# A change to a kernel

A Trainium2 kernel in raw Bass. Each change is traced through the code before it is run; then its result is given, and at the end why.

## The inputs

From the reference program:

~~~python
D_MODEL = 2048
BATCH = 1
SEQ = 128
DEPTH = 2
DEC_BATCH = 1
DEC_SEQ = 128
PAST_LEN = 128
GRID_W = 64
HEAD_DIM = 64
BLK = 128
A_HEADS = 8
A_KV_HEADS = 2
A_GROUP = A_HEADS // A_KV_HEADS
WIN = 128
DIFF_HEADS = 4
DIFF_V_DIM = 2 * HEAD_DIM
NA_HEADS = 8
NA_ROWS = 8
NA_COLS = 16
F_GROUPS = 4
F_GROUP_W = 128
N_BRANCH = 4
BR_W = A_HEADS * HEAD_DIM
IN_W = A_HEADS * HEAD_DIM + 2 * A_KV_HEADS * HEAD_DIM + 2 * DIFF_HEADS * 2 * HEAD_DIM + DIFF_HEADS * DIFF_V_DIM + 3 * NA_HEADS * HEAD_DIM + F_GROUPS * F_GROUP_W
N_GROUPS = 4
EXP_PER_GROUP = 4
N_EXPERTS = N_GROUPS * EXP_PER_GROUP
TOP_K = 2
D_EXPERT = 256
ROPE_BASE = 10000.0
EPS = 1e-6
NEG = -1e30
kernel_name = 'hybrid_diffusion_prefix_trunk_step'
F32 = jnp.float32
_drawn_inputs = setup_inputs
def setup_inputs(seed: int = 0) -> dict:
    key = jax.random.key(seed)
    ks = iter(jax.random.split(key, 40))
    def nrm(shape, scale=1.0):
        return jax.random.normal(next(ks), shape, F32) * scale
    D = D_MODEL
    return {
        'x_prompt': nrm((BATCH, SEQ, D)),
        'x_sample': nrm((DEC_BATCH, DEC_SEQ, D)),
        'cache_attn_k': nrm((DEC_BATCH, DEPTH, PAST_LEN, A_KV_HEADS, HEAD_DIM)),
        'cache_attn_v': nrm((DEC_BATCH, DEPTH, PAST_LEN, A_KV_HEADS, HEAD_DIM)),
        'cache_diff_k': nrm((DEC_BATCH, DEPTH, PAST_LEN, DIFF_HEADS, 2, HEAD_DIM)),
        'cache_diff_v': nrm((DEC_BATCH, DEPTH, PAST_LEN, DIFF_HEADS, DIFF_V_DIM)),
        'cache_na_k': nrm((DEC_BATCH, DEPTH, PAST_LEN, NA_HEADS, HEAD_DIM)),
        'cache_na_v': nrm((DEC_BATCH, DEPTH, PAST_LEN, NA_HEADS, HEAD_DIM)),
        'c': nrm((DEC_BATCH, D)),
        'c_ctx': nrm((D,)),
        'w_mod': nrm((DEPTH, D, 6 * D), D ** -0.5),
        'b_mod': nrm((DEPTH, 6 * D), 0.01),
        'norm1_g': 1.0 + nrm((DEPTH, D), 0.05),
        'w_in': nrm((DEPTH, D, IN_W), D ** -0.5),
        'attn_sink': nrm((DEPTH, A_HEADS)),
        'diff_lambda': nrm((DEPTH, 4, HEAD_DIM), 0.1),
        'diff_sub_g': 1.0 + nrm((DEPTH, DIFF_V_DIM), 0.05),
        'na_rpb': nrm((DEPTH, NA_HEADS, 2 * NA_ROWS - 1, 2 * NA_COLS - 1), 0.1),
        'w_branch': nrm((DEPTH, N_BRANCH, BR_W, D), BR_W ** -0.5),
        'w_gate': nrm((DEPTH, D, N_BRANCH * D), D ** -0.5),
        'b_gate': nrm((DEPTH, N_BRANCH * D), 0.01),
        'w_out': nrm((DEPTH, D, D), D ** -0.5),
        'norm2_g': 1.0 + nrm((DEPTH, D), 0.05),
        'w_router_group': nrm((DEPTH, D, N_GROUPS), D ** -0.5),
        'b_router_group': nrm((DEPTH, N_GROUPS), 0.01),
        'w_router_expert': nrm((DEPTH, D, N_EXPERTS), D ** -0.5),
        'b_router_expert': nrm((DEPTH, N_EXPERTS), 0.01),
        'w_exp_gate': nrm((DEPTH, N_EXPERTS, D, D_EXPERT), D ** -0.5),
        'w_exp_up': nrm((DEPTH, N_EXPERTS, D, D_EXPERT), D ** -0.5),
        'w_exp_down': nrm((DEPTH, N_EXPERTS, D_EXPERT, D), D_EXPERT ** -0.5),
        'final_g': 1.0 + nrm((D,), 0.05),
    }
def setup_inputs(seed=0):
    import zlib
    import numpy as np
    out = dict(_drawn_inputs(seed))
    spreads = {}
    factors = {'b_gate': 3.48,
     'b_router_group': 3.093,
     'attn_sink': 8.0,
     'na_rpb': 2.879,
     'b_router_expert': 3.01}
    for name, (base, spread) in spreads.items():
        noise = np.random.default_rng([zlib.crc32(name.encode()), seed]).standard_normal(out[name].shape)
        drawn = base * np.exp(spread * noise) if base else spread * noise
        out[name] = __import__('jax').numpy.asarray(drawn.astype(out[name].dtype))
    for name, factor in factors.items():
        out[name] = (out[name] * factor).astype(out[name].dtype)
    return out
~~~

## The kernel

This version passes the check below. Parts that the changes do not touch are left out, as marked.

~~~python
import math
from contextlib import ExitStack
import numpy as np
import concourse.bass as bass
from concourse import mybir
F32 = mybir.dt.float32
F32R = mybir.dt.float32r
U32 = mybir.dt.uint32
I32 = mybir.dt.int32
ALU = mybir.AluOpType
ACT = mybir.ActivationFunctionType
AX = mybir.AxisListType
P = 128
TILES = 2
PROMPT, SAMPLE = 0, 1
COLS = 512
KB = 4
# ... lines 18 to 20 left out
HALF = 2
HALVES = KB // HALF
HD = 64
# ... lines 24 to 27 left out
def need(engine, semaphore, count):
    if not (isinstance(count, int) and count <= 0):
        engine.wait_ge(semaphore, count)
class Cursor:
    def __init__(self):
        self.at = {}
        self.loop = None
        self.first = False
    def next(self, name):
        k = self.at.get(name, 0)
        self.at[name] = k + 1
        if self.loop is None:
            return k
        register, first, start, rates = self.loop
        return (register - first) * rates.get(name, 0) + k
    def done(self, name):
        k = self.next(name)
        self.at[name] -= 1
        return k
    def parity(self, name, slots):
        return self.at.get(name, 0) % slots
    def rounds(self, engine, count, body, left_out=None):
        start = dict(self.at)
        self.first = True
        body(0)
        self.first = False
        rates = {n: k - start.get(n, 0) for n, k in self.at.items()}
        for n, k in (left_out or {}).items():
            self.at.setdefault(n, 0)
            rates[n] = rates.get(n, 0) + k
        start = dict(self.at)
        if count == 1:
            return
        with engine.Fori(1, count) as i:
            self.loop = (i, 1, start, rates)
            body(i)
            self.loop = None
        for n, k in start.items():
            if self.at[n] != k:
                assert self.at[n] - k == rates[n]
                self.at[n] = k + rates[n] * (count - 1)
def shape_constants():
# ... lines 70 to 84 left out
    pick = np.zeros((P, 4, P), np.float32)
    for b in range(4):
        pick[b, b] = pick[32 + b, b] = 1.0
# ... lines 88 to 90 left out
    which = np.tile(np.arange(16, dtype=np.float32), (P, 1))
# ... lines 92 to 97 left out
    places, at = {}, 0
# ... lines 99 to 102 left out
def trunk(nc, io, places, sizes):
    D = io["x_prompt"].shape[2]
    DEPTH = io["attn_sink"].shape[0]
    NK = D // P
    NE, DE, IN_W = sizes
    NCH = D // COLS
    MODS = 6 * D // COLS
    UPC = NK // KB
    FIRST = 2 * D // COLS
    def mod_stage(l, stage):
        spans = {"fourier": [(l, MODS - 4, MODS - 3)], "attention": [(l, MODS - 3, MODS)]}
        if l + 1 < DEPTH:
            spans = {"fourier": [(l, MODS - 4, MODS - 2)], "attention": [(l, MODS - 2, MODS), (l + 1, 0, 4)],
                     "norm": [(l + 1, 4, FIRST)]}
        return [(m, c) for m, a, b in spans.get(stage, []) for c in range(a, b)]
# ... lines 118 to 135 left out
    with ExitStack() as ctx:
# ... lines 137 to 149 left out
        in_high = place("in_high", [P, NK, TILES, P], F32R)
        in_low = place("in_low", [P, NK, TILES, P], F32R)
        by_slot = place("by_slot", [P, NK, 2 * P], at=spot[0] - 32768)
        by_token_t = place("by_token_t", [P, NK, TILES, P], at=spot[0] - 16384)
# ... lines 154 to 158 left out
        proj = place("proj", [P, TILES, IN_W])
# ... lines 160 to 172 left out
        normed = place("normed", [P, TILES, D], at=region + 4 * NE * 4 * TILES * P - 16384)
# ... lines 174 to 182 left out
        full = place("full", [P, 2, COLS], at=full_at)
# ... lines 184 to 192 left out
        pick = place("pick", [36, 4, P], F32R)
        mod = place("mod", [P, 2, MODS * 4, 2])
        gains = place("gains", [P, 2 * DEPTH, NK])
        scale_t = place("scale_t", [P, NK, TILES])
# ... lines 197 to 217 left out
        sum_sq, rstd = small[:, 0:2], small[:, 2:4]
# ... lines 219 to 233 left out
        banks = [ctx.enter_context(nc.psum_tensor(f"bank{i}", [P, 512], F32)) for i in range(8)]
        turn_banks, mod_bank = banks[5:7], banks[7]
        back_banks = (turn_banks, (banks[4], mod_bank))
        def sem(name):
            return ctx.enter_context(nc.semaphore(name))
        raw_in = [sem(f"raw_in{i}") for i in range(RAW_SLOTS)]
        high_ready, unit_used = sem("high_ready"), sem("unit_used")
        low_ready = [sem(f"low_ready{i}") for i in range(RAW_SLOTS)]
        chunk_read, gate_ready = sem("chunk_read"), sem("gate_ready")
        mod_in = [sem(f"mod_in{i}") for i in range(MOD_SLOTS)]
        dense_in = [sem(f"dense_in{i}") for i in range(2)]
        dense_used, dense_summed, dense_stored = sem("dense_used"), sem("dense_summed"), sem("dense_stored")
        mod_used, mod_copied, mod_turned, mod_stored = sem("mod_used"), sem("mod_copied"), sem("mod_turned"), sem("mod_stored")
        hid_turned, hid_high_ready, hid_stored = sem("hid_turned"), sem("hid_high_ready"), sem("hid_stored")
        start_in, start_turned, cond_sig, cond_ready = sem("start_in"), sem("start_turned"), sem("cond_sig"), sem("cond_ready")
        pick_in, pick_ready, vectors_in = sem("pick_in"), sem("pick_ready"), sem("vectors_in")
# ... lines 250 to 255 stand in the diff
        hankel_ready = sem("hankel_ready")
        f_first, f_copied, f_second = sem("f_first"), sem("f_copied"), sem("f_second")
        qk_turned, qk_ready = sem("qk_turned"), sem("qk_ready")
        scored, top_ready, exp_ready, weights_ready = sem("scored"), sem("top_ready"), sem("exp_ready"), sem("weights_ready")
        p_turned, p_ready, pv_done, out_high, out_low = sem("p_turned"), sem("p_ready"), sem("pv_done"), sem("out_high"), sem("out_low")
        sub_squares, sub_mean, sub_root, sub_ready, sub_turned = sem("sub_squares"), sem("sub_mean"), sem("sub_root"), sem("sub_ready"), sem("sub_turned")
        row_summed, row_ready = sem("row_summed"), sem("row_ready")
        merged_turned, merged_high, merged_low = sem("merged_turned"), sem("merged_high"), sem("merged_low")
        routed, route_top, route_exp, comb_ready = sem("routed"), sem("route_top"), sem("route_exp"), sem("comb_ready")
        gate_diag_ready, mixer_diag_ready = sem("gate_diag_ready"), sem("mixer_diag_ready")
        final_in, final_scaled, out_stored, cache_stored = sem("final_in"), sem("final_scaled"), sem("out_stored"), sem("cache_stored")
        x_ready = sem("x_ready")
        numbers_in, keys_ready, keys_spread, sort_ready = sem("numbers_in"), sem("keys_ready"), sem("keys_spread"), sem("sort_ready")
        unsort_turned, unsort_ready, comb_sorted = sem("unsort_turned"), sem("unsort_ready"), sem("comb_sorted")
        back_turned, back_copied = sem("back_turned"), sem("back_copied")
        sort_summed, slots_high, slots_low = sem("sort_summed"), sem("slots_high"), sem("slots_low")
        slots_kept = sem("slots_kept")
        windows_ready, window_high, window_low = sem("windows_ready"), sem("window_high"), sem("window_low")
        out_sorted_high, out_back, added = sem("out_sorted_high"), sem("out_back"), sem("added")
# ... lines 275 to 303 left out
        def _(sp):
            at = Cursor()
            def load(src, width=COLS):
# ... lines 307 to 309 left out
                sp.dma_start(raw_w[:, slot, :, 0:width], src).then_inc(raw_in[slot], 16)
            def load_mod(l, c):
                for j in range(UPC):
                    slot = at.parity("mod_unit", MOD_SLOTS)
                    need(sp, mod_used, at.next("mod_unit") - MOD_SLOTS + 1)
                    sp.dma_start(mod_w[:, slot, :, :], unit("w_mod", (c + l * MODS) * UPC + j)).then_inc(mod_in[slot], 16)
# ... lines 316 to 324 left out
            sp.dma_start(normed[0:NK, 0, 0:P], io["c_ctx"].rearrange("(k p) -> k p", p=P)).then_inc(start_in, 16)
            sp.dma_start(normed[NK:2 * NK, 0, 0:P], io["c"].rearrange("a (k p) -> (a k) p", p=P)).then_inc(start_in, 16)
            for l in range(DEPTH):
                sp.dma_start(normed[0:MODS * 4, 0, (1 + l) * P:(2 + l) * P],
                             io["b_mod"][l].rearrange("(k p) -> k p", p=P)).then_inc(start_in, 16)
            for l in range(DEPTH):
                for i, n in enumerate(("norm1_g", "norm2_g")):
                    r = (2 * l + i) * NK
                    sp.dma_start(normed[r:r + NK, 0, 3 * P:4 * P],
# ... lines 334 to 342 stand in the diff
                sp.dma_start(sinks[:, l, :], io["attn_sink"][l:l + 1, :].broadcast_to([P, A_H])).then_inc(vectors_in, 16)
                sp.dma_start(router_b[:, l, 0:4], io["b_router_group"][l:l + 1, :].broadcast_to([P, 4])).then_inc(vectors_in, 16)
                sp.dma_start(router_b[:, l, 4:20], io["b_router_expert"][l:l + 1, :].broadcast_to([P, 16])).then_inc(vectors_in, 16)
            for l in range(DEPTH):
                def operands():
# ... lines 348 to 353 left out
                    sp.dma_start(lam_in[:, :, :], io["diff_lambda"][l:l + 1].broadcast_to([P, 4, HD])).then_inc(lam_in_s, 16)
# ... lines 355 to 377 left out
                def mixers():
# ... lines 379 to 381 left out
                    for name, a, n in (("new_attn_k", AK, 128), ("new_attn_v", AV, 128), ("new_diff_k", BK, 512),
                                       ("new_diff_v", BV, 512), ("new_na_k", CK, 512), ("new_na_v", CV, 512)):
                        dst = io[name][0, l]
                        dst = dst.rearrange("s h m d -> s (h m d)") if name == "new_diff_k" else dst.rearrange("s h d -> s (h d)")
# ... lines 386 to 456 left out
        def _(act):
            at = Cursor()
            def split_high(width=COLS):
                slot, part = at.parity("unit", RAW_SLOTS), at.parity("unit", SPLIT_SLOTS)
                u = at.next("unit")
                k = at.next(f"in{slot}")
                act.wait_ge(raw_in[slot], k * 16 + 16)
                for h in range(HALVES):
                    need(act, unit_used, (u - SPLIT_SLOTS) * HALVES + h + 1)
                    ks = slice(h * HALF, (h + 1) * HALF)
                    act.activation(high_w[:, part, ks, 0:width], raw_w[:, slot, ks, 0:width], ACT.Copy).then_inc(high_ready, 1)
            def split_early(half):
# ... lines 469 to 472 left out
                ks = slice(half * HALF, (half + 1) * HALF)
                act.activation(high_w[:, part, ks, :], raw_w[:, slot, ks, :], ACT.Copy).then_inc(high_ready, 1)
# ... lines 475 to 478 left out
                act.wait_ge(mod_used, mods_done.units)
            mods_done.units = UPC * FIRST
            def root_mean_square():
                for t in range(TILES):
                    act.activation(normed[:, t, :], x[:, t, :], ACT.Square, accum_out=sum_sq[:, t:t + 1]).then_inc(squares, 1)
# ... lines 484 to 506 stand in the diff
                    for t in range(TILES):
                        dst, src = proj[:, t, bass.ds(col, width)], banks[copy_proj.pair * 2 + t][:, 0:width]
                        if isinstance(col, int) and col == AQ:
                            dst = dst.rearrange("p (h a d) -> p a h d", a=2, d=HD)
                            src = src.rearrange("p (a h d) -> p a h d", a=2, d=HD)
                        copied = act.activation(dst, src, ACT.Copy)
                        if t == 0:
                            continue
                        copied.then_inc(chunk_read, 1)
                at.at["chunk"] = at.at.get("chunk", 0) - 1
# ... lines 517 to 530 stand in the diff
                split_high(IN_REST)
                copy_proj.pair = (l * LAYER_CHUNKS + 1) % 2
                copy_proj((IN_CHUNKS - 1) * COLS, COLS, 2)
                split_high(IN_REST)
                split_high(IN_REST)
                copy_proj.pair = l * LAYER_CHUNKS % 2
                copy_proj(IN_CHUNKS * COLS, IN_REST, 0)
                def out_copy(first, step, t, source, scale=1.0):
                    n = at.next("out")
                    dst = br_high[:, first:first + step * (source.shape[1] - 1) + 1:step, t, :]
                    act.activation(dst, source, ACT.Copy, scale=scale).then_inc(out_high, 1)
                for t in (SAMPLE, PROMPT):
                    n = at.next("fourier")
                    act.wait_ge(f_first, n + 1)
                    for g in range(2):
                        for part, scale in ((0, 1.0 / P), (1, -1.0 / P)):
                            src = banks[g][:, :].rearrange("p (g c n) -> p g c n", g=2, c=2)[:, :, part, :]
                            dst = e_buf[:, t, g * 512:(g + 1) * 512].rearrange("p (g c n) -> p g c n", g=2, c=2)[:, :, part, :]
# ... lines 549 to 554 left out
                def copy_qk(j):
# ... lines 556 to 558 left out
                    for i in range(TURNS[j]):
                        n = min(4, n_blocks(b, t) - 4 * i)
                        act.wait_ge(qk_turned, at.next("qk") + 1)
                        act.activation(qk_t[:, j % 2, 4 * i:4 * i + n, :],
                                       turn_banks[i % 2][:, 0:n * P].rearrange("p (k n) -> p k n", n=P), ACT.Copy,
                                       scale=HD ** -0.5 if i == 0 else 1.0).then_inc(qk_ready, 1)
                def exps(G):
# ... lines 566 to 572 left out
                    for r in range(4):
                        bank, c = score_row(G, r, t)
                        k = 4 * (G % 2) + r
                        done = act.activation(e_buf[:, G % 2, r * w:(r + 1) * w], bank[:, c:c + w], ACT.Exp,
                                              bias=neg_top[:, k:k + 1], accum_out=esum[:, k:k + 1])
# ... lines 578 to 643 left out
                def mixer_row_copy(i):
                    t, g = i // KB, i % KB
                    act.wait_ge(row_summed, 2 * ROWS * l + i + 1)
                    act.activation(mixer_row[:, t, g * COLS:(g + 1) * COLS], turn_banks[i % 2][:, :], ACT.Copy).then_inc(row_ready, 1)
                def merged_copies():
                    for t in range(TILES):
                        act.wait_ge(merged_turned, at.next("merged") + 1)
                        act.activation(merged_t_high[:, :, t, :], turn_banks[t][:, :].rearrange("p (k n) -> p k n", n=P), ACT.Copy).then_inc(merged_high, 1)
                def w_out_splits():
                    for m in range(NCH):
                        split_high()
                        at.next("chunk")
                at.rounds(act, NCH, gates, W_OUT_SLOTS | {"chunk": NCH, "merged": TILES})
                split_high()
                split_high()
                merged_copies()
                split_high()
                split_high()
                at.at["chunk"] += NCH
# ... lines 663 to 669 stand in the diff
                for i in range(2):
                    copy_back(i)
                act.wait_ge(route_top, 2 * l + 1)
                for t in range(TILES):
                    done = act.activation(route[:, t, 64:68], route[:, t, 0:4], ACT.Exp, bias=route[:, t, 41:42],
                                          accum_out=route[:, t, 42:43])
# ... lines 676 to 681 left out
                for q in range(NK // 2):
                    act.wait_ge(sort_summed, NK // 2 * l + q + 1)
                    src = banks[2 + q % 2][:, :].rearrange("p (k n) -> p k n", k=2)
                    act.activation(win_high[:, 2 * q:2 * q + 2, :], src[:, :, 0:P], ACT.Copy).then_inc(slots_high, 1)
                    act.activation(by_slot[:, 2 * q:2 * q + 2, :], src, ACT.Copy).then_inc(slots_kept, 1)
# ... lines 687 to 690 left out
                def unsort_copies():
                    act.wait_ge(unsort_turned, l + 1)
                    for h in range(2):
                        act.activation(unsort[:, 2 * h:2 * h + 2, :, :].rearrange("p g t n -> p (g t n)"), turn_banks[h][:, :], ACT.Copy).then_inc(unsort_ready, 1)
                    act.activation(unsort_rest[:, :, :].rearrange("p t n -> p (t n)"), mod_bank[:, 0:TILES * P], ACT.Copy).then_inc(unsort_ready, 1)
# ... lines 696 to 708 left out
                def window_piece(j, first):
                    at.next("window")
                    if first is not None:
                        act.wait_ge(unit_used, (at.done("unit") - UPC + 1) * HALVES)
                        ks = slice(j * KB, (j + 1) * KB)
# ... lines 714 to 772 left out
        def _(dve):
            at = Cursor()
            def split_low(width=COLS, beside=None):
                slot, part = at.parity("unit", RAW_SLOTS), at.parity("unit", SPLIT_SLOTS)
                u = at.next("unit")
                for h in range(HALVES):
                    dve.wait_ge(high_ready, u * HALVES + h + 1)
                    ks = slice(h * HALF, (h + 1) * HALF)
# ... lines 781 to 800 left out
            def split_early(half):
                slot, part, u = at.parity("unit", RAW_SLOTS), at.parity("unit", SPLIT_SLOTS), at.done("unit")
                dve.wait_ge(high_ready, u * HALVES + half + 1)
                ks = slice(half * HALF, (half + 1) * HALF)
                dve.tensor_tensor(low_w[:, part, ks, :], raw_w[:, slot, ks, :], high_w[:, part, ks, :].bitcast(F32),
                                  ALU.subtract).then_inc(low_ready[slot], 1)
                if half == HALVES - 1:
                    at.next("unit")
            def mod_copy():
                m = at.next("mod_copy")
                dve.wait_ge(mod_used, m * UPC + UPC)
                need(dve, mod_turned, m)
                dve.tensor_copy(mod_sums[:, :], mod_bank[:, :]).then_inc(mod_copied, 1)
            def mod_store(layer, c):
                m = at.next("mod_store")
                dve.wait_ge(mod_turned, m + 1)
                own = mod[:, layer, bass.ds(c * 4, 4), :]
                dve.tensor_tensor(own, own, mod_bank[:, 0:8].rearrange("p (k w) -> p k w", w=2), ALU.add).then_inc(mod_stored, 1)
            def mod_step(units):
                for unit in range(max(units, 1)):
                    if at.done("mod_store") < at.done("mod_copy"):
                        mod_store(*MOD_ORDER[at.done("mod_store")])
                    if units:
                        at.at["mod_unit"] = at.done("mod_unit") + 1
                    if at.done("mod_unit") // UPC > at.done("mod_copy"):
                        mod_copy()
            def root_mean_square():
                n = at.next("norm")
                dve.wait_ge(squares, 2 * n + 2)
                dve.tensor_scalar(sum_sq, sum_sq, 1.0 / D, EPS, ALU.mult, ALU.add)
# ... lines 831 to 849 stand in the diff
                for i in range(2 * KB):
                    t, g = i // KB, i % KB
                    n = at.next("norm_group")
                    dve.wait_ge(norm_turned, n + 1)
# ... lines 854 to 871 stand in the diff
            dve.tensor_copy(mod[:, :, :, :].rearrange("p l k w -> p (l k) w"),
                            mod_bank[:, 32:32 + DEPTH * MODS * 4].unsqueeze(2).broadcast_to([P, DEPTH * MODS * 4, 2]))
            dve.tensor_copy(gains[:, :, :].rearrange("p l k -> p (l k)"), mod_bank[:, 224:224 + 4 * NK])
            dve.tensor_tensor(cond[:, :, 0:2].rearrange("p k w -> p w k"),
# ... lines 876 to 891 stand in the diff
                        slot = at.parity("dense", 2)
                        def products(k):
                            dve.drain()
                            if k == 0:
                                dense_wait()
                            for w in range(2):
# ... lines 898 to 904 stand in the diff
                at.rounds(dve, IN_CHUNKS // 2, w_in_pair)
                for j in range(UPC):
                    split_low(IN_REST)
                at.next("chunk")
                dve.wait_ge(chunk_read, LAYER_CHUNKS * l + IN_CHUNKS + 1)
                cos, sin = (constant("rope")[:, i * 32:(i + 1) * 32].rearrange("p (x f) -> p x f", x=2) for i in range(2))
                for a, n in ((AQ, 10), (BQ, 16)):
                    pair = proj[:, SAMPLE, a:a + n * HD].rearrange("p (h x y f) -> p h x y f", x=2, y=2, f=HD // 4)
# ... lines 913 to 923 left out
                    dve.tensor_tensor(two, two, u, ALU.add).then_inc(roped, 1)
# ... lines 925 to 929 left out
                dve.tensor_reduce(lam_sum, quad[:, :, 0, :], AX.X, ALU.add).then_inc(lam_sum_ready, 1)
                dve.wait_ge(hankel_in, 64 * (l + 1))
                dve.tensor_tensor(hankel[:, :, :], hankel[:, :, :], mask.unsqueeze(1).broadcast_to([P, C_H, P]), ALU.add).then_inc(hankel_ready, 1)
# ... lines 933 to 1013 left out
                def merge(pair, b, n, after):
# ... lines 1015 to 1020 left out
                    cols = bass.ds(n * COLS, COLS)
                    for t in range(TILES):
                        dst = merged[:, t, :] if b == 0 else prod[:, t, :]
# ... lines 1024 to 1031 left out
                def add_to_x(m, after):
# ... lines 1033 to 1036 left out
                    cols = slice(m * COLS, (m + 1) * COLS)
# ... lines 1038 to 1062 left out
                def gates(n):
                    r = at.next("bg")
                    for b in range(4):
                        later = b or not at.first
                        for j in range(UPC):
# ... lines 1068 to 1077 left out
                            if b == 0 and j == 1:
                                dve.wait_ge(bg_high, r + 1)
                                dve.tensor_tensor(bg_split[32:36, :], bg_raw[32:36, :], bg_split[32:36, :].bitcast(F32), ALU.subtract).then_inc(bg_ready, 1)
# ... lines 1081 to 1101 left out
                add_to_x(0, 2)
                split_low()
                add_to_x(1, 2)
                add_to_x(2, 1)
                add_to_x(3, 0)
                gate_mod_store(1, NCH - 1)
# ... lines 1108 to 1114 stand in the diff
                    dve.tensor_tensor(route[:, :, a:a + n], logits[:, :, c:c + n],
                                      router_b[:, l, c:c + n].unsqueeze(1).broadcast_to([P, 2, n]), ALU.add)
                dve.drain()
                def best(cols):
                    for t in range(TILES):
                        dve.max(picked[:, t, :], route[:, t, cols])
# ... lines 1121 to 1126 left out
                dve.tensor_scalar(route[:, :, 41:42], picked[:, :, 0:1], -1.0, None, ALU.mult).then_inc(route_top, 1)
# ... lines 1128 to 1130 left out
                    dve.tensor_scalar(groups_of[:, t, 0:4], constant("which")[:, 0:4], route[:, t, 40:41], None, ALU.is_equal)
                    done = dve.tensor_scalar(groups_of[:, t, 4:9], constant("which")[:, 0:5], route[:, t, 40:41], None, ALU.is_gt)
# ... lines 1133 to 1154 left out
                before = earlier[:, 0:18].rearrange("p (t n) -> p t n", t=2)[:, :, 0:4]
# ... lines 1156 to 1184 left out
                    dve.tensor_scalar(comb[:, t, :], constant("which"), route[:, t, 44:45], route[:, t, 46:47], ALU.is_equal, ALU.mult)
                    dve.tensor_scalar(route[:, t, 48:64], constant("which"), route[:, t, 45:46], route[:, t, 47:48], ALU.is_equal, ALU.mult)
# ... lines 1187 to 1213 left out
                def hid_rest(e, bank):
                    dve.wait_ge(hid_high_ready, at.next("hid") + 1)
                    cols = bass.ds(e * 512, 512)
# ... lines 1217 to 1220 left out
                def window_piece(j, first):
                    n = at.next("window")
                    if first is not None:
                        dve.wait_ge(window_high, n + 1)
                        ks = slice(j * KB, (j + 1) * KB)
# ... lines 1226 to 1262 left out
                def add_back(n, out):
                    dve.drain()
                    dve.wait_ge(out_back, at.next("add_back") * GROUP_N + GROUP_N)
                    cols = bass.ds(n * COLS, COLS)
# ... lines 1267 to 1269 left out
                    dve.tensor_tensor(x[:, :, cols], x[:, :, cols], prod[:, :, :], ALU.add).then_inc(added, 1)
# ... lines 1271 to 1287 left out
                at.rounds(dve, NCH // 2, down_pair)
                sorted_rest((first_pair + 1) % 2)
                add_back(NCH - 1, back_banks[1])
            root_mean_square()
            dve.wait_ge(final_in, 16)
            for t in range(TILES):
                dve.scalar_tensor_tensor(x[:, t, :], x[:, t, :], rstd[:, t:t + 1], final_gain[:, :], ALU.mult, ALU.mult).then_inc(final_scaled, 1)
# ... lines 1295 to 1304 stand in the diff
                    for k in range(KB):
                        if k % HALF == 0:
                            pe.wait_ge(low_ready[slot], u * HALVES + k // HALF + 1)
                        kk = first_block + j * KB + k
                        for t in range(TILES):
                            out = banks[2 * pair + t][:, 0:width]
                            start = j == 0 and k == 0
                            stop = j == blocks // KB - 1 and k == KB - 1
                            pe.matmul(out, highs[:, kk, t, :], high_w[:, part, k, 0:width], start=start, stop=False)
                            pe.matmul(out, highs[:, kk, t, :], low_w[:, part, k, 0:width], start=False, stop=False)
                            done = pe.matmul(out, lows[:, kk, t, :], high_w[:, part, k, 0:width], start=False, stop=stop)
                        if k % HALF == HALF - 1:
                            done.then_inc(unit_used, 1)
                    if j == 2 and bias is not None:
                        bias(pair)
            def mod_units(units):
                for _ in range(units):
                    slot, j = at.parity("mod_unit", MOD_SLOTS), at.parity("mod_unit", UPC)
                    at.next("mod_unit")
                    if j == 0:
                        need(pe, mod_stored, at.next("mod_chunk"))
                    pe.wait_ge(mod_in[slot], at.next(f"mod_in{slot}") * 16 + 16)
                    for k in range(KB):
                        done = pe.matmul(mod_bank[32 * k:32 * k + 32, :], cond[:, j * KB + k, :], mod_w[:, slot, k, :],
                                         start=j == 0, stop=j == UPC - 1)
                    done.then_inc(mod_used, 1)
            def mod_turn():
                pe.wait_ge(mod_copied, at.next("mod_turn") + 1)
                for k in range(4):
                    done = pe.matmul(mod_bank[:, 2 * k:2 * k + 2], mod_sums[:, k * P:(k + 1) * P], fold, start=True, stop=True)
                done.then_inc(mod_turned, 1)
# ... lines 1336 to 1349 left out
                done.then_inc(dense_summed, 1)
            def turn(bank, col, src, width=P):
                return pe.transpose(bank[:, col:col + width], src, ident[0:src.shape[0], 0:src.shape[0]])
            def route_logits(i):
                t, g = i // KB, i % KB
# ... lines 1355 to 1361 stand in the diff
                    if g == 0:
                        pe.wait_ge(normed_ready, at.next("norm") + 1)
                    need(pe, norm_full, n - 1)
                    for k in range(KB):
# ... lines 1366 to 1395 stand in the diff
                at.at["dense_done"] = DENSE_LAYER * l + DENSE_IN
                pe.wait_ge(chunk_read, LAYER_CHUNKS * l + IN_CHUNKS + 1)
                for t in (SAMPLE, PROMPT):
                    n = at.next("fourier")
                    need(pe, f_copied, n)
                    for g in range(4):
                        done = pe.matmul(banks[g // 2][:, g % 2 * 256:g % 2 * 256 + 256],
                                         proj[:, t, FF + g * P:FF + (g + 1) * P], fourier, start=True, stop=True)
# ... lines 1404 to 1466 left out
                def values(G):
# ... lines 1468 to 1477 left out
                    for r in ((0, 2) if b == "B" else range(4)):
                        head = rows[r][3]
                        a, width = value_cols(b, head)
# ... lines 1481 to 1531 left out
                def gates(n):
                    for b in range(4):
# ... lines 1534 to 1537 left out
                        if b == 0 and not at.first:
                            pe.wait_ge(chunk_read, at.done("chunk") - 1)
# ... lines 1540 to 1548 left out
                        if b == 3:
                            dense_sums(mod_bank, gate_mod_acc, (1,), used)
                at.rounds(pe, NCH, gates, {n: k for n, k in W_OUT_SLOTS.items() if n[:2] != "in"} | {"chunk": NCH, "merged": TILES})
                pe.wait_ge(chunk_read, at.done("chunk"))
                turn_merged()
                w_out()
# ... lines 1555 to 1561 stand in the diff
                    need(pe, back_copied, 2 * KB * l + i - 1)
                    for k in range(KB):
                        done = turn(banks[i % 2], k * P, by_token_t[:, g * KB + k, t, :])
                    done.then_inc(back_turned, 1)
                for i in range(2):
                    turn_back(i)
# ... lines 1568 to 1577 left out
                mods = len(mod_stage(l, "turn back")) * UPC // (2 * KB)
# ... lines 1579 to 1586 left out
                for q in range(NK // 2):
                    need(pe, slots_low, NK // 2 * l + q - 1)
                    for k in range(2):
                        for t in range(TILES):
                            kk = 2 * q + k
# ... lines 1592 to 1633 left out
                def expert_chunk(turned_bank, piece, row, windows):
                    pair = at.parity("chunk", 2)
                    need(pe, chunk_read, at.next("chunk") - 1)
                    for j in range(UPC):
# ... lines 1638 to 1648 left out
                        for k in range(KB):
                            if k % HALF == 0:
                                pe.wait_ge(low_ready[slot], u * HALVES + k // HALF + 1)
                            kk = j * KB + k
                            high, low = high_w[:, part, k, :], low_w[:, part, k, :]
# ... lines 1654 to 1680 left out
                def down_units(pair, g, windows):
                    for unit in (2 * g, 2 * g + 1):
# ... lines 1683 to 1685 left out
                        for k in range(KB):
                            if k % HALF == 0:
                                pe.wait_ge(low_ready[slot], u * HALVES + k // HALF + 1)
                            kk = unit * KB + k
# ... lines 1690 to 1743 left out
def kernel(**inputs):
    import concourse.bacc as bacc
    from concourse.bass_utils import run_bass_kernel_spmd
    const, places, pick, numbers = shape_constants()
# ... lines 1748 to 1753 left out
    def units(name, w):
        k, n = w.shape[-2:]
        cols = min(COLS, n)
# ... lines 1757 to 1777 left out
    io = {n: nc.dram_tensor("in_" + n, a.shape, F32, kind="ExternalInput").ap() for n, a in arrays.items()}
    io |= {n: nc.dram_tensor("out_" + n, s, F32, kind="ExternalOutput").ap() for n, s in outs.items()}
# ... lines 1780 to 1782 left out
~~~

## The check

Each version is built for the chip and then run in the instruction-level simulator with its race detector on. The run must end, and the outputs must be finite and agree with the reference within bounds. A version can fail by a data race, a semaphore race, a deadlock, NaN or inf, wrong values, a read of memory that it has not written, or a refusal by the build. The simulator fills memory that was never written with NaN and refuses most reads of bytes that still belong to an earlier tile. The race detector takes semaphore waits and drains, with what follows from them, as order. Queue order serves between TensorE's matmuls and transposes, except in the row-tile case below; on another engine it does not order a compute instruction's write after an earlier compute instruction's read, whatever the distance. It also counts as data races, when nothing orders them, two engines on one PSUM bank and 32-partition quadrant, reads included; two matmuls from different row tiles of one tiling mode into one bank and quadrant; and two Pool instructions in which different Q7 cores both read or both write the same 16 partitions, the cores being counted from each operand's start partition. A wait on an engine's compute instruction covers its earlier compute instructions. Most reads of SBUF or PSUM bytes last written under another tensor's name are refused, padding included.

## Change 1, to the kernel above

~~~diff
--- before.py
+++ after.py
@@ -250,6 +250,7 @@
         bg_in, bg_clear, bg_high, bg_ready = sem("bg_in"), sem("bg_clear"), sem("bg_high"), sem("bg_ready")
         squares, mean_ready, root_ready, normed_ready = sem("squares"), sem("mean_ready"), sem("root_ready"), sem("normed_ready")
         norm_turned, norm_full, norm_high, norm_low = sem("norm_turned"), sem("norm_full"), sem("norm_high"), sem("norm_low")
+        quarter_scaled, quarter_turned, quarter_full, scales_ready = sem("quarter_scaled"), sem("quarter_turned"), sem("quarter_full"), sem("scales_ready")
         roped = sem("roped")
         cache_a_in, cache_bc_in, hankel_in, lam_in_s, router_in = sem("cache_a_in"), sem("cache_bc_in"), sem("hankel_in"), sem("lam_in_s"), sem("router_in")
         lam_sum_ready, lam_exp_ready = sem("lam_sum_ready"), sem("lam_exp_ready")
@@ -334,9 +335,9 @@
                                  io[n][l].rearrange("(k p) -> k p", p=P)).then_inc(start_in, 16)
             sp.dma_start(x[:, PROMPT, :], io["x_prompt"][0]).then_inc(x_ready, 16)
             sp.dma_start(x[:, SAMPLE, :], io["x_sample"][0]).then_inc(x_ready, 16)
-            def mod_start(c):
-                load_mod(0, c)
-            at.rounds(sp, FIRST, mod_start)
+            for g in range(KB):
+                load_mod(0, g)
+                load_mod(0, KB + g)
             sp.dma_start(proj[0:36, 0, 0:4 * P], io["pick"][0:36, :]).then_inc(pick_in, 16)
             for l in range(DEPTH):
                 sp.dma_start(sub_g[:, l:l + 1], io["diff_sub_g"][l].rearrange("(p a) -> p a", a=1)).then_inc(vectors_in, 16)
@@ -484,23 +485,34 @@
                     act.drain()
                 act.wait_ge(mean_ready, at.next("norm") + 1)
                 act.activation(rstd, rstd, ACT.Sqrt).then_inc(root_ready, 1)
-            def norm():
-                for i in range(2 * KB):
-                    t, g = i // KB, i % KB
-                    act.wait_ge(norm_full, at.next("norm_group") + 1)
+            def modulate_quarter(l, g):
+                act.wait_ge(scales_ready, KB * l + g + 1)
+                for t in range(TILES):
+                    i = 2 * KB * l + TILES * g + t
+                    act.wait_ge(quarter_turned, i + 1)
+                    need(act, norm_low, i - 1)
+                    for k in range(KB):
+                        kk = g * KB + k
+                        done = act.activation(full[:, t, k * P:(k + 1) * P], turn_banks[t][:, k * P:(k + 1) * P], ACT.Identity,
+                                              bias=mod[:, l, kk, t:t + 1], scale=scale_t[:, kk, t:t + 1])
+                    done.then_inc(quarter_full, 1)
+                    act.drain()
                     act.activation(in_high[:, g * KB:(g + 1) * KB, t, :],
-                                   full[:, i % 2, :].rearrange("p (k n) -> p k n", n=P), ACT.Copy).then_inc(norm_high, 1)
+                                   full[:, t, :].rearrange("p (k n) -> p k n", n=P), ACT.Copy).then_inc(norm_high, 1)
             act.wait_ge(start_turned, 1)
             act.activation(sig[:, 0, 0:2 * NK], mod_bank[:, 0:2 * NK], ACT.Sigmoid).then_inc(cond_sig, 1)
             act.wait_ge(x_ready, 32)
             root_mean_square()
-            act.wait_ge(pick_in, 16)
-            act.activation(pick[:, :, :], proj[0:36, 0, 0:4 * P].rearrange("p (b n) -> p b n", b=4), ACT.Copy).then_inc(pick_ready, 1)
             for l in range(DEPTH):
                 if l:
                     act.wait_ge(added, NCH * l)
                     root_mean_square()
-                norm()
+                    modulate_quarter(l, 0)
+                else:
+                    for g in range(KB):
+                        modulate_quarter(l, g)
+                    act.wait_ge(pick_in, 16)
+                    act.activation(pick[:, :, :], proj[0:36, 0, 0:4 * P].rearrange("p (b n) -> p b n", b=4), ACT.Copy).then_inc(pick_ready, 1)
                 def copy_proj(col, width, after):
                     at.next("chunk")
                     act.wait_ge(unit_used, (at.done("unit") - after) * HALVES)
@@ -517,14 +529,18 @@
                 mods_done()
                 def w_in_pair(i):
                     for h in range(2):
-                        split_high()
-                        split_high()
+                        for j in range(2):
+                            split_high()
+                            if l and at.first and h == 0:
+                                modulate_quarter(l, j + 1)
                         if h or not at.first:
                             copy_proj.pair = (l * LAYER_CHUNKS + h + 1) % 2
                             copy_proj((i * 2 + h - 1) * COLS, COLS, 2)
                         else:
                             at.next("chunk")
                         split_high()
+                        if l and at.first and h == 0:
+                            modulate_quarter(l, 3)
                         split_high()
                 at.rounds(act, IN_CHUNKS // 2, w_in_pair)
                 split_high(IN_REST)
@@ -663,7 +679,6 @@
                 at.at["row"] = 2 * ROWS * l + ROWS
                 act.wait_ge(chunk_read, at.done("chunk"))
                 root_mean_square()
-                at.at["norm_group"] += 2 * KB
                 def copy_back(i):
                     act.wait_ge(back_turned, at.next("back_turned") + 1)
                     act.activation(by_token[:, i % 2, i // 2 * COLS:(i // 2 + 1) * COLS], banks[i % 2][:, :], ACT.Copy).then_inc(back_copied, 1)
@@ -831,19 +846,27 @@
                 dve.drain()
                 dve.reciprocal(rstd, sum_sq).then_inc(mean_ready, 1)
                 dve.wait_ge(root_ready, n + 1)
-            def norm(l, which, mod_units=0):
-                shift, scale, gain = 48 * which, 48 * which + 16, 2 * l + which
-                if l or which:
-                    root_mean_square()
+            def scale_quarters(l, g, n):
+                ks = slice(g * KB, (g + n) * KB)
+                return dve.scalar_tensor_tensor(scale_t[:, ks, :], mod[:, l, NK + g * KB:NK + (g + n) * KB, :], 1.0,
+                                                gains[:, 2 * l, ks].unsqueeze(2).broadcast_to([P, n * KB, 2]), ALU.add, ALU.mult)
+            def scaled_quarters():
+                for g in range(KB):
+                    for t in range(TILES):
+                        cols = slice(g * COLS, (g + 1) * COLS)
+                        dve.tensor_scalar(normed[:, t, cols], x[:, t, cols], rstd[:, t:t + 1], None, ALU.mult).then_inc(quarter_scaled, 1)
+            def low_quarter(l, g):
+                for t in range(TILES):
+                    dve.wait_ge(norm_high, 2 * KB * l + TILES * g + t + 1)
+                    dst = slice(g * KB, (g + 1) * KB)
+                    dve.tensor_tensor(in_low[:, dst, t, :], full[:, t, :].rearrange("p (k n) -> p k n", n=P),
+                                      in_high[:, dst, t, :].bitcast(F32), ALU.subtract).then_inc(norm_low, 1)
+            def norm2(l, mod_units=0):
+                shift, scale, gain = 48, 64, 2 * l + 1
+                root_mean_square()
                 dve.drain()
                 dve.scalar_tensor_tensor(scale_t[:, :, :], mod[:, l, scale:scale + NK, :], 1.0,
                                          gains[:, gain, :].unsqueeze(2).broadcast_to([P, NK, 2]), ALU.add, ALU.mult)
-                def low(i):
-                    t, g = i // KB, i % KB
-                    dve.wait_ge(norm_high, at.next("norm_low") + 1)
-                    dst = slice(g * KB, (g + 1) * KB)
-                    dve.tensor_tensor(in_low[:, dst, t, :], full[:, i % 2, :].rearrange("p (k n) -> p k n", n=P),
-                                      in_high[:, dst, t, :].bitcast(F32), ALU.subtract).then_inc(norm_low, 1)
                 def scaled(t):
                     dve.tensor_scalar(normed[:, t, :], x[:, t, :], rstd[:, t:t + 1], None, ALU.mult).then_inc(normed_ready, 1)
                 scaled(0)
@@ -854,18 +877,12 @@
                     dve.drain()
                     for k in range(KB):
                         kk = g * KB + k
-                        dst = by_token_t[:, kk, t, :] if which else full[:, i % 2, k * P:(k + 1) * P]
-                        done = dve.tensor_scalar(dst, turn_banks[i % 2][:, k * P:(k + 1) * P],
+                        done = dve.tensor_scalar(by_token_t[:, kk, t, :], turn_banks[i % 2][:, k * P:(k + 1) * P],
                                                  scale_t[:, kk, t:t + 1], mod[:, l, shift + kk, t:t + 1], ALU.mult, ALU.add)
                     done.then_inc(norm_full, 1)
                     if i == 0:
                         scaled(1)
-                    elif not which:
-                        low(i - 1)
                     mod_step(mod_units)
-                if not which:
-                    dve.wait_ge(norm_high, at.done("norm_low") + 1)
-                    low(2 * KB - 1)
             dve.wait_ge(cond_sig, 1)
             dve.memset(cond[:, :, :], 0.0)
             dve.drain()
@@ -876,16 +893,27 @@
                               mod_bank[:, 0:2 * NK].rearrange("p (w k) -> p w k", w=2),
                               sig[:, 0, 0:2 * NK].rearrange("p (w k) -> p w k", w=2), ALU.mult).then_inc(cond_ready, 1)
             root_mean_square()
-            def mod_start(c):
-                mod_copy()
-                mod_store(0, c)
-            at.rounds(dve, FIRST, mod_start)
+            dve.drain()
+            scaled_quarters()
+            for g in range(KB):
+                for c in (g, KB + g):
+                    mod_copy()
+                    mod_store(0, c)
+                dve.drain()
+                scale_quarters(0, g, 1).then_inc(scales_ready, 1)
+                if g:
+                    low_quarter(0, g - 1)
+            low_quarter(0, KB - 1)
             at.at["mod_unit"] = UPC * FIRST
             dve.wait_ge(vectors_in, 16 * 4 * DEPTH)
             for l in range(DEPTH):
                 dve.tensor_scalar(sub_g[:, l:l + 1], sub_g[:, l:l + 1], 1.0 - LAM[l], None, ALU.mult)
             for l in range(DEPTH):
-                norm(l, 0)
+                if l:
+                    root_mean_square()
+                    dve.drain()
+                    scale_quarters(l, 0, KB).then_inc(scales_ready, KB)
+                    scaled_quarters()
                 def w_in_pair(i):
                     unit_rows(i)
                     for d in range(DENSE):
@@ -898,7 +926,11 @@
                                 done = dense_product(in_mod_acc[:, d, w, :], in_mod_w[:, slot, k, :], unit_cond[:, k, w:w + 1], at.first and k == 0)
                             if k == KB - 1:
                                 done.then_inc(dense_used, 1)
+                        if l and at.first and d < 2:
+                            low_quarter(l, 2 * d)
                         split_low(beside=products)
+                        if l and at.first and d < 2:
+                            low_quarter(l, 2 * d + 1)
                         split_low(beside=lambda h: products(HALVES + h))
                     at.next("chunk")
                     at.next("chunk")
@@ -1108,7 +1140,7 @@
                 at.at["row"] = 2 * ROWS * l + 2 * ROWS
                 dve.wait_ge(router_in, 32 * (l + 1))
                 dve.memset(route[:, :, 0:8], -3e38)
-                norm(l, 1, len(mod_stage(l, "norm")) * UPC // (2 * KB))
+                norm2(l, len(mod_stage(l, "norm")) * UPC // (2 * KB))
                 dve.wait_ge(routed, l + 1)
                 logits = banks[4][:, 0:64].rearrange("p (t n) -> p t n", t=2)
                 for a, n, c in ((0, 4, 0), (8, 16, 4)):
@@ -1295,10 +1327,12 @@
         @block.tensor
         def _(pe):
             at = Cursor()
-            def chunk(highs, lows, first_block, blocks, width=COLS, bias=None):
+            def chunk(highs, lows, first_block, blocks, width=COLS, bias=None, before=None):
                 pair = at.parity("chunk", 2)
                 need(pe, chunk_read, at.next("chunk") - 1)
                 for j in range(blocks // KB):
+                    if before is not None:
+                        before(j)
                     part, slot = at.parity("unit", SPLIT_SLOTS), at.parity("unit", RAW_SLOTS)
                     at.next("unit")
                     u = at.next(f"split{slot}")
@@ -1355,7 +1389,15 @@
                 for k in range(g * KB, (g + 1) * KB):
                     done = pe.matmul(banks[4][:, t * 32:t * 32 + 20], by_token_t[:, k, t, :], router_raw[:, k, :], start=k == 0, stop=k == NK - 1)
                 return done
-            def norm(mods=0, routes=False):
+            def turn_quarter(l, g):
+                for t in range(TILES):
+                    i = 2 * KB * l + TILES * g + t
+                    pe.wait_ge(quarter_scaled, i + 1)
+                    need(pe, quarter_full, i - 1)
+                    for k in range(KB):
+                        done = turn(turn_banks[t], k * P, normed[:, t, (g * KB + k) * P:(g * KB + k + 1) * P])
+                    done.then_inc(quarter_turned, 1)
+            def norm2(mods=0):
                 for i in range(2 * KB):
                     t, g = i // KB, i % KB
                     n = at.next("norm_group")
@@ -1366,30 +1408,37 @@
                         done = turn(turn_banks[i % 2], k * P, normed[:, t, (g * KB + k) * P:(g * KB + k + 1) * P])
                     done.then_inc(norm_turned, 1)
                     mod_step(mods)
-                    if routes and i >= 2:
+                    if i >= 2:
                         route_logits(i - 2)
-                if routes:
-                    pe.wait_ge(norm_full, at.done("norm_group") - 1)
-                    route_logits(2 * KB - 2)
-                    pe.wait_ge(norm_full, at.done("norm_group"))
-                    route_logits(2 * KB - 1).then_inc(routed, 1)
+                pe.wait_ge(norm_full, at.done("norm_group") - 1)
+                route_logits(2 * KB - 2)
+                pe.wait_ge(norm_full, at.done("norm_group"))
+                route_logits(2 * KB - 1).then_inc(routed, 1)
             pe.wait_ge(start_in, 16 * (3 + DEPTH + 2 * DEPTH))
             turn(mod_bank, 0, normed[0:2 * NK, 0, 0:P], 2 * NK)
             for l in range(DEPTH):
                 turn(mod_bank, 32 + l * MODS * 4, normed[0:MODS * 4, 0, (1 + l) * P:(2 + l) * P], MODS * 4)
             turn(mod_bank, 224, normed[0:4 * NK, 0, 3 * P:4 * P], 4 * NK).then_inc(start_turned, 1)
             pe.wait_ge(cond_ready, 1)
-            def mod_start(c):
+            turn_quarter(0, 0)
+            for g in range(KB):
                 mod_units(UPC)
                 mod_turn()
-            at.rounds(pe, FIRST, mod_start)
+                if g:
+                    turn_quarter(0, g)
+                mod_units(UPC)
+                mod_turn()
             pe.wait_ge(pick_ready, 1)
             for l in range(DEPTH):
-                norm()
-                pe.wait_ge(norm_low, 2 * KB * (l + 1))
+                if l:
+                    turn_quarter(l, 0)
+                def before_unit(j):
+                    if l and j + 1 < KB:
+                        turn_quarter(l, j + 1)
+                    pe.wait_ge(norm_low, 2 * KB * l + TILES * (j + 1))
                 def w_in_pair(i):
                     for h in range(2):
-                        chunk(in_high, in_low, 0, NK)
+                        chunk(in_high, in_low, 0, NK, before=before_unit if at.first and h == 0 else None)
                 at.rounds(pe, IN_CHUNKS // 2, w_in_pair)
                 chunk(in_high, in_low, 0, NK, IN_REST)
                 dense_sums(turn_banks[0], in_mod_acc, range(DENSE), DENSE_LAYER * l + DENSE_IN)
@@ -1555,7 +1604,7 @@
                 pe.wait_ge(dense_stored, STORES * (l + 1))
                 at.at["row"] = 2 * ROWS * l + ROWS
                 pe.wait_ge(router_in, 32 * (l + 1))
-                norm(len(mod_stage(l, "norm")) * UPC // (2 * KB), routes=True)
+                norm2(len(mod_stage(l, "norm")) * UPC // (2 * KB))
                 mod_step(0)
                 def turn_back(i):
                     t, g = i % 2, i // 2
~~~

### Trace

1. The diff, in order.
 - Four new semaphores: `quarter_scaled`, `quarter_turned`, `quarter_full`, `scales_ready`.
 - SP: the `mod_start` rounds become unrolled loads in the order 0,4,1,5,2,6,3,7.
 - ACT: `norm` becomes `modulate_quarter` (reads `turn_banks[t]`, `mod`, `scale_t`; writes `full`, `in_high`). The `pick` copy moves behind layer 0's quarters. For l=1, quarters 1 to 3 go inside the first w_in trip. The `norm_group` bump goes.
 - DVE: `scale_quarters`, `scaled_quarters` and `low_quarter` are new, and `norm2` keeps only the second norm. The start is unrolled.
 - PE: `chunk` gains `before`. `turn_quarter` and `norm2` are new, the start is unrolled, and `before_unit` waits `norm_low`.

2. Does the new chunk order match on every engine? FIRST = 2·2048/512 = 8 and UPC = 16/4 = 4. SP loads `load_mod(0, g)`, then `load_mod(0, KB + g)`. DVE stores `for c in (g, KB + g)`. PE takes units anonymously, two groups of four per g. `mod_store` adds into `mod[:, 0, 4c:4c+4]`, so after trip g the shift blocks 4g..4g+3 and scale blocks 16+4g..16+4g+3 are present. ACT reads bias `mod[:, l, kk]` with kk=4g+k, and `scale_quarters` reads NK+4g onward. They match. The unit totals stay 32 and the copy and store totals 8, so later `MOD_ORDER` positions are kept.

3. Layer 0: does any cycle of waits exist? DVE finishes `scaled_quarters` first (`quarter_scaled`=8). PE turns quarter 0, then runs chunk 0: mod_used 4, DVE copies (1), PE `mod_turn`, DVE stores (1). Chunk 4 follows the same way, and `scales_ready`=1. At g=1 PE runs one chunk, then `turn_quarter(0,1)`: i=2 needs `quarter_full`≥1 and i=3 needs ≥2. ACT's quarter 0 needs `scales_ready`≥1 and `norm_low`≥-1 and ≥0, so it proceeds. DVE then stores chunk 5, scales quarter 1 and runs `low_quarter(0,0)`, giving `norm_low`=2. ACT's quarter 1 needs `norm_low`≥1 and ≥2: met. At g=3, i=6 needs `quarter_full`≥5, from ACT's quarter 2, which needs `scales_ready`≥3 and `norm_low`≥3; DVE published both before its next block on PE's second chunk of g=3. The last `low_quarter(0,3)` brings 8. No cycle.

4. Does ACT read modulation operands too early? `mod_store` is followed by `dve.drain()`, and `scale_quarters(...).then_inc(scales_ready, 1)` comes after it; ACT waits KB·l+g+1. One wait covers both `mod` and `scale_t`. The first `mod_store` reads `mod` from the earlier DVE copy; its `mod_turned` wait follows `mod_copied`, a later DVE instruction, so that copy is covered too. Bias and scale are `[P,1]` SBUF fp32 pointers, legal for ACTIVATE, and its PSUM input and SBUF output are legal.

5. PSUM: bank t is written again at i after `need(pe, quarter_full, i - 1)`, meaning ACT finished i-2, the same bank. ACT starts after `quarter_turned` i+1. For l=1, `turn_quarter(1,0)` waits `quarter_scaled` 9, which follows DVE's last `add_back`, so the old readers of banks 5 and 6 are done. `chunk` uses banks 0 to 3. `dense_sums(turn_banks[0], ...)` follows PE's `norm_low` 16 wait, behind ACT's last read.

6. `full` and the splits. ACT rewrites `full[:, t]` after `norm_low` ≥ i-1, which is DVE's read of i-2. ACT then drains before reading its own `full`. DVE reads after `norm_high`. PE's wait on 8l+2(j+1) covers `in_low` blocks 4j.. and, through `norm_high`, `in_high`. Later quarters write other blocks. Old PE reads of `in_high` precede the turns on the PE queue, whose matmuls complete in program order.

7. Does l=1's interleave deadlock? ACT order: q0, unit 0, q1, unit 1, q2, unit 2, q3, unit 3. DVE: low0, split0, low1, split1, low2, split2, low3, split3. PE: turn0; turn1, `norm_low`≥10, unit 0; turn2, ≥12, unit 1; turn3, ≥14, unit 2; ≥16, unit 3.
 - q1 needs turn1 (i=10, `quarter_full`≥9 from q0) and `norm_low`≥9 from low0: both available.
 - q2 needs turn2 behind unit 0, which needs split0, ahead of low1 on DVE.
 - q3 needs turn3 behind unit 1, which needs split1 and `norm_low` 12: both precede low2.
 With two split slots, ACT's unit 2 needs unit 0 used, already implied by q2. The order is acyclic. `DENSE` is not printed, but eight units per pair at two a trip make it 4, so `d < 2` reaches all quarters.

8. Counters. `scales_ready` is raised by KB in layer 1: 4+4=8, against waits 5 to 8. Is an increment of 4 on a compute instruction refused? The Trainium skill's overview says compute semaphores increment by 1, while the Bass rules say they can. `then_inc` takes a count and no printed check refuses it; a residual doubt stays. `norm_turned`, `norm_full` and `norm_group` now advance 8 per layer on both sides, and `normed_ready` 2 per layer against PE's two waits. Quarter indices are explicit, so `rounds` rates are unchanged, and `at.first` keeps quarters out of the loop.

9. The moved `pick`. ACT reads `proj[0:36, 0, 0:512]` and later overwrites it in `copy_proj`; ACT's queue alone would not order that. `pick_ready` is waited by PE before its first `chunk`, and `copy_proj` waits `unit_used` from those matmuls. The order holds. ACT reaches the copy once PE's turns, all before the `pick_ready` wait, are done.

10. `normed`. ACT's Square output lands there after `start_turned`; DVE overwrites after `squares`; PE reads after `quarter_scaled`. In `norm2`, ACT's Square comes behind chunks PE issued after the turns. `scaled_quarters` reads `rstd` after `root_ready`. In layer 1 `scale_t` is rewritten whole after `norm2`'s DVE reads, with a drain between. Ordered.

11. Lifetimes. `full` and `normed` now live from the modulation start in layer 0 and into the first w_in trip in layer 1. What shares `full_at` and the `normed` region, and what `unit_rows` and `operands` wait on, is left out; no printed line shows an overlap.

12. Weighing: the printed lines close orders, counts and slots. The riskiest new access is ACT's rewrite of `full[:, t]` in the layer 1 interleave, closed by `need(act, norm_low, i - 1)`. Leftover doubts are unseen aliasing and the increment of KB. The forecast is a pass.

Verdict before the run: it passes the check (chance of passing: 75 in 100).

### Result

The version passed the check. It also gave the right result on a Trainium2 chip.

## Why change 1 passed

A near version deadlocked:

~~~text
DeadlockException: Deadlock detected!
simulate(): machine quiescent with 14 timeline(s) still parked — deadlock:
  Core 0: PE waits for ACT, ACT waits for SP, SP waits for PE.
  The program has branches, so an instruction said to be still to come may never run.
  Core 0: PE is stuck at I-10167 (Matmult, kernel.py:1386): quarter_full (Sem149) is 0 and must be >= 1. ACT I-1891 (Activation, kernel.py:496) would add 1, but comes 5 instructions after I-1885, where ACT is stuck; 15 more instructions would add to it.
[cut]
~~~

From that version to this one:

~~~diff
--- before.py
+++ after.py
@@ -504,6 +504,4 @@
             act.wait_ge(x_ready, 32)
             root_mean_square()
-            act.wait_ge(pick_in, 16)
-            act.activation(pick[:, :, :], proj[0:36, 0, 0:4 * P].rearrange("p (b n) -> p b n", b=4), ACT.Copy).then_inc(pick_ready, 1)
             for l in range(DEPTH):
                 if l:
@@ -514,4 +512,6 @@
                     for g in range(KB):
                         modulate_quarter(l, g)
+                    act.wait_ge(pick_in, 16)
+                    act.activation(pick[:, :, :], proj[0:36, 0, 0:4 * P].rearrange("p (b n) -> p b n", b=4), ACT.Copy).then_inc(pick_ready, 1)
                 def copy_proj(col, width, after):
                     at.next("chunk")
~~~

The place most easily broken is the move of the `pick` copy on ACT. SP issues the `pick` load only after all the `load_mod` calls: 8 chunks of 4 units, 32 in all. Each after the first `MOD_SLOTS` is held by `need(sp, mod_used, at.next("mod_unit") - MOD_SLOTS + 1)`, so `pick_in` depends on PE progress through `mod_used`.

The new start makes PE depend on ACT in the middle of those units. After 12 of them, `turn_quarter(0, 1)` waits `quarter_full` ≥ 1 at i=2, which only ACT's quarter 0 supplies.

In the near version `act.wait_ge(pick_in, 16)` stood before the quarters, and the message prints the cycle: "PE waits for ACT, ACT waits for SP, SP waits for PE", with `quarter_full` at 0. I-1885, where ACT is stuck waiting for SP, fits that wait, since moving it with its copy is all that the repair changes; the printed part of the message does not name its semaphore, and `MOD_SLOTS` is not printed.

Here the wait follows `modulate_quarter(l, g)` for all four g. Quarter 3 waits `scales_ready` 4, which DVE raises after storing chunk 7, the eighth and last. So `mod_used` is already 32, and nothing SP needs to issue the `pick` load can depend on ACT's `pick` wait. PE's `pick_ready` wait comes after its last turn and unit. The rule, that ACT's later instructions stay behind a wait on its queue, comes from the code and the message.

The trace in hindsight. Step 9 decided it only in part: "ACT reaches the copy once PE's turns, all before the `pick_ready` wait, are done" is true. It does not ask what supplies `pick_in`, and step 3 closes "No cycle" over PE, ACT and DVE without SP, whose loads the near version's cycle runs through. Step 12 therefore names the rewrite of `full` as the riskiest access and misses the closer risk.

The pass settles the doubt in step 8 about an increment of KB and the aliasing in step 11; the separate chip run also gave the right result. In step 7 "two split slots" is a guess, since `SPLIT_SLOTS` is left out.

To carry over. When a change makes one engine wait on another inside a stretch that also frees DMA slots, follow every wait ahead of the new work to its DMA, and include the loads queued before that DMA on SP.
